# A change to a kernel

A Trainium2 kernel in Tile. Each change is traced through the code before it is run; then its result is given, and at the end why.

## The inputs

From the reference program:

~~~python
D_MODEL = 1024
BATCH = 1
SEQ = 512
DEPTH = 2
HEAD_DIM = 64
GRID_W = 64
NA_HEADS = D_MODEL // (4 * HEAD_DIM)
NA_WIN_H = 8
NA_WIN_W = 16
MLA_HEADS = 3 * D_MODEL // (8 * HEAD_DIM)
MLA_Q_LORA = D_MODEL // 4
MLA_KV_LORA = D_MODEL // 8
MLA_NOPE = 64
MLA_ROPE = 32
MLA_V = 64
MLA_BLOCK = 128
SWA_HEADS = 3 * D_MODEL // (8 * HEAD_DIM)
SWA_KV_HEADS = 2
SWA_WINDOW = 128
SWA_BLOCK = 128
ROPE_THETA = 10000.0
N_EXPERTS = 16
EC_CAPACITY = 2
D_EXPERT = D_MODEL
RMS_EPS = 1e-6
NEG_INF = -1e30
A_W = NA_HEADS * HEAD_DIM
B_W = MLA_HEADS * MLA_V
C_W = SWA_HEADS * HEAD_DIM
D_MIX = A_W + B_W + C_W
IN_WIDTHS = (A_W, A_W, A_W,
             MLA_Q_LORA, MLA_KV_LORA, MLA_ROPE,
             SWA_HEADS * HEAD_DIM, SWA_KV_HEADS * HEAD_DIM, SWA_KV_HEADS * HEAD_DIM)
IN_COLS = sum(IN_WIDTHS)
IN_OFFSETS = tuple(int(v) for v in np.cumsum(IN_WIDTHS)[:-1])
kernel_name = 'hybrid_na_mla_swa_ec_encoder'
_drawn_inputs = setup_inputs
def setup_inputs(seed: int = 0) -> dict:
    key = jax.random.key(seed)
    ks = jax.random.split(key, 17)
    f32 = jnp.float32
    def nrm(k, shape, scale):
        return jax.random.normal(k, shape, f32) * scale
    def gain(k, shape):
        return 1.0 + 0.05 * jax.random.normal(k, shape, f32)
    return {
        'x': nrm(ks[0], (BATCH, SEQ, D_MODEL), 1.0),
        'attn_norm': gain(ks[1], (DEPTH, D_MODEL)),
        'w_in': nrm(ks[2], (DEPTH, D_MODEL, IN_COLS), D_MODEL ** -0.5),
        'na_rpb': nrm(ks[3], (DEPTH, NA_HEADS, 2 * NA_WIN_H - 1, 2 * NA_WIN_W - 1), 0.1),
        'mla_q_norm': gain(ks[4], (DEPTH, MLA_Q_LORA)),
        'mla_w_uq': nrm(ks[5], (DEPTH, MLA_Q_LORA, MLA_HEADS * (MLA_NOPE + MLA_ROPE)), MLA_Q_LORA ** -0.5),
        'mla_kv_norm': gain(ks[6], (DEPTH, MLA_KV_LORA)),
        'mla_w_ukv': nrm(ks[7], (DEPTH, MLA_KV_LORA, MLA_HEADS * (MLA_NOPE + MLA_V)), MLA_KV_LORA ** -0.5),
        'swa_sink': nrm(ks[8], (DEPTH, SWA_HEADS), 1.0),
        'group_norm': gain(ks[9], (DEPTH, D_MIX)),
        'w_out': nrm(ks[10], (DEPTH, D_MIX, D_MODEL), D_MIX ** -0.5),
        'ffn_norm': gain(ks[11], (DEPTH, D_MODEL)),
        'w_router': nrm(ks[12], (DEPTH, D_MODEL, N_EXPERTS), D_MODEL ** -0.5),
        'w_gate': nrm(ks[13], (DEPTH, N_EXPERTS, D_MODEL, D_EXPERT), D_MODEL ** -0.5),
        'w_up': nrm(ks[14], (DEPTH, N_EXPERTS, D_MODEL, D_EXPERT), D_MODEL ** -0.5),
        'w_down': nrm(ks[15], (DEPTH, N_EXPERTS, D_EXPERT, D_MODEL), D_EXPERT ** -0.5),
        'final_norm': gain(ks[16], (D_MODEL,)),
    }
def setup_inputs(seed=0):
    import zlib
    import numpy as np
    out = dict(_drawn_inputs(seed))
    spreads = {}
    factors = {'swa_sink': 8.0}
    for name, (base, spread) in spreads.items():
        noise = np.random.default_rng([zlib.crc32(name.encode()), seed]).standard_normal(out[name].shape)
        drawn = base * np.exp(spread * noise) if base else spread * noise
        out[name] = __import__('jax').numpy.asarray(drawn.astype(out[name].dtype))
    for name, factor in factors.items():
        out[name] = (out[name] * factor).astype(out[name].dtype)
    return out
~~~

## The kernel

This version passes the check below. Parts that the changes do not touch are left out, as marked.

~~~python
from contextlib import ExitStack
from types import SimpleNamespace
import numpy as np
import concourse.bass as bass
import concourse.tile as tile
from concourse import mybir
F32 = mybir.dt.float32
F32R = mybir.dt.float32r
BF16 = mybir.dt.bfloat16
AF = mybir.ActivationFunctionType
ALU = mybir.AluOpType
AX = mybir.AxisListType
P = 128
D = 1024
S = 512
NT = S // P
KD = D // P
DEPTH = 2
NEXP = 16
# ... lines 20 to 46 left out
PSB = [2, 1, 1]
KN = {'wol': 0, 'wob': 0, 'woa': 0, 'oa0': 1, 'oan': 2, 'oc': 7, 'gl': 2, 'op': 0, 'fp': 0, 'hp': 8, 'sk': 0, 'tail': 5, 'p0': 0, 'm0': 0, 'm1': 3, 'm2': 0, 'm3': 0, 'l1': 0, 't1': 1, 'ms': [4, 2, 2], 'fv': 0, 'ov': 0, 'b1': 4, 'st': [1, 1, 2, 2, 2], 'pin': 1, 'lp': 0, 'qt': 1, 'qp': 1, 'd0': 0, 'd1': 0, 'd2': 0, 'd3': 0, 'd4': 3, 'd5': 2, 'd6': 3}
EVS = {'inC': [4, 1], 'NA': [5, 3], 'up': [2, 1], 'MLA': [3, 2]}
def build(tc, x, w_in, w_uq, w_ukv, w_out, w_gate, w_up, w_down, pv, wr, cst, nab, fin, out):
    nc = tc.nc
    ctx = ExitStack()
    with ctx:
        const = ctx.enter_context(tc.tile_pool(name="const", bufs=1))
        bpool = ctx.enter_context(tc.tile_pool(name="big", bufs=NB_B))
        spool = ctx.enter_context(tc.tile_pool(name="sm", bufs=1))
# ... lines 57 to 62 left out
        def big(s, dt=F32):
            return bpool.tile([P, 2048], dt, name=nm(s), tag="b")
        CUT = {"cp0": (0, 0, 512, 1), "cp1": (0, 512, 512, 1), "cp2": (0, 1024, 512, 1), "kpn": (0, 1536, 128, 1),
# ... lines 66 to 70 left out
        OWN = {"sb": 2, "PT": 2, "qn": 1, "kn": 1}
        TY, TY0 = 3, NMIX + 320
        cut, turn, tys = [], dict.fromkeys([*CUT, *OWN], 0), {}
        def recut(n):
            cut[:] = [big("cut", F32R if i == 0 else F32) for i in range(n)]
        def sm(s, dt=F32, n=512):
            i, o, w, m = CUT.get(s, (0, 0, 0, 0)) if cut else (0, 0, 0, 0)
            own = OWN.get(s, 0)
            j = turn[s] % (m + own)
            turn[s] += 1
            if j < own:
                return spool.tile([P, 512], dt, name=nm(s), tag=s, bufs=own)
            o += (j - own) * w
            t = cut[i][:, o:o + (n if dt != BF16 else n // 2)]
            return t.bitcast(dt) if dt == BF16 else t
# ... lines 86 to 91 left out
        p_in, p_s, p_t, p_q, p_o = bank("in", 2), bank("S", 2), bank("tr", PSB[0]), bank("trq", 1) if PSB[1] else None, bank("o", PSB[2])
# ... lines 93 to 108 left out
        def hd(ap, n):
            return ap.rearrange("p (h d) -> p h d", h=n)
        def act(o, i, scale=None):
            if scale is None:
                nc.scalar.activation(o, i, AF.Copy)
            else:
                nc.scalar.activation(o, i, AF.Copy, scale=scale)
# ... lines 116 to 119 left out
        def sub(eng, o, i, hi):
            eng.tensor_tensor(o, i, hi.bitcast(F32), op=ALU.subtract)
        def T32(o, i):
            nc.tensor.transpose(o, i, ident)
        def TR(o, i):
            nc.tensor.transpose(o, i, ident_r)
# ... lines 126 to 221 left out
        def pv_unit(o, b, kbs, scores, v_of, softmax):
            PTs = []
            nk = len(kbs) * P
            for a in range(2):
                sp = p_s()
                scores(sp[:, :nk], a, b, kbs)
                sb = sm("sb")
                softmax(sb[:, :nk], sp[:, :nk], a, b)
                pt = p_t()
                for i in range(len(kbs)):
                    T32(pt[:, i * P:(i + 1) * P], sb[:, i * P:(i + 1) * P])
                PT = sm("PT")
                evac(PT[:, :nk], pt[:, :nk])
                PTs.append(PT)
# ... lines 236 to 239 left out
        def group_ssq(sq, acc, first):
            pq = p_t()
# ... lines 242 to 245 left out
            else:
                nc.vector.tensor_tensor(acc, acc, pq[:, :NT], op=ALU.add)
        tq_n = [0]
        def p_tq(dt=F32):
            tq_n[0] += 1
            return p_q(dt) if tq_n[0] % 3 == 0 else p_t(dt)
        BAND = [list(range(max(0, b - 1), min(4, b + 2))) for b in range(NT)]
        def split(raw, wh, wl, eng=None):
            pool_scale(wh, raw)
            sub(eng or nc.vector, wl, raw, wh)
        def open_layer(L):
            self = SimpleNamespace()
            w, hT = {}, {}
            def load(j):
                raw = big("wraw")[:, :1536].rearrange("p (k n) -> p k n", n=384)
                nc.sync.dma_start(raw, w_in[L, j * 512:(j + 1) * 512, 1184:1568].rearrange("(k p) n -> p k n", p=P))
                w[j] = raw, *(big(n, F32R)[:, :1536].rearrange("p (k n) -> p k n", n=384) for n in ("wh", "wl"))
            def transposes(j, bank=p_t):
                tiles = [big("hT", F32R) for _ in range(2)]
                hT[j] = [x.rearrange("p (k t) -> p k t", k=4) for x in tiles]
                for k in range(j * 4, j * 4 + 4):
                    pt = bank()
                    for t in range(NT):
                        T32(pt[:, t * P:(t + 1) * P], h[j][:, t, k % 4 * P:(k % 4 + 1) * P])
# ... lines 270 to 282 left out
            def proj(o, wt, t, k):
                ts = slice(t * P, (t + 1) * P)
                mm3(o, self.hi(k)[:, ts], self.lo(k)[:, ts], *wt, k == 0, k == KD - 1)
# ... lines 286 to 289 left out
        for L in range(DEPTH):
# ... lines 291 to 293 left out
            def load_in(c0, n, L=L):
                raw = big("wraw")[:, :KD * n].rearrange("p (k n) -> p k n", n=n)
                nc.sync.dma_start(raw, w_in[L, :, c0:c0 + n].rearrange("(k p) n -> p k n", p=P))
                wh = big("wh", F32R)
                wl = wh[:, 1024:] if n <= 128 else big("wl", F32R)
                wh = wh[:, :KD * n].rearrange("p (k n) -> p k n", n=n)
                wl = wl[:, :KD * n].rearrange("p (k n) -> p k n", n=n)
                for j in range(2):
                    ks = slice(j * 4, j * 4 + 4)
# ... lines 303 to 316 left out
            nc.sync.dma_start(cut[3][:, :NMIX - NWR], cst[:, NRES:C_TRI])
            nc.sync.dma_start(cut[3][:, NMIX - NWR:NMIX], wr[L])
            swm = cut[3][:, C_SWM - NRES:C_SWM - NRES + 384]
            ropeC, ropeS, mlaC, mlaS = (cut[3][:, o - NRES:o - NRES + NT * d].rearrange("p (t d) -> p t d", d=d)
                                        for o, d in ((C_RC, 64), (C_RS, 64), (C_MC, 32), (C_MS, 32)))
            first.transposes(1, p_t if L == 0 or not KN["t1"] else p_ti)
# ... lines 323 to 327 left out
            for n in range(2):
                for t in range(NT):
                    junk = sm("jk", BF16)
# ... lines 331 to 333 left out
            nc.vector.tensor_tensor(ssq, ssq2[:, :NT], ssq2[:, NT:], op=ALU.add)
            r1 = rstd(ssq, NT, 1.0 / D, "n1")
            r8 = ty("r8", NT)
            nc.vector.tensor_scalar(r8, r1, 0.125, None, op0=ALU.mult)
            MR = big("MR", F32R)
            chl = []
            def latent_units():
                def load():
                    st["wB"] = []
                    for j in range(2):
                        raw = big("wraw")[:, :1664].rearrange("p (k n) -> p k n", n=416)
                        nc.sync.dma_start(raw, w_in[L, j * 512:(j + 1) * 512, 768:1184]
                                          .rearrange("(k p) n -> p k n", p=P))
                        w = [big(n, F32R)[:, :1664].rearrange("p (k n) -> p k n", n=416) for n in ("wh", "wl")]
                        for i in range(2):
                            ks = slice(i * 2, i * 2 + 2)
                            split(raw[:, ks], w[0][:, ks], w[1][:, ks])
                        st["wB"].append(w)
                def tile_(t):
                    if t == 0:
                        st["ssm"] = ty("ssm", 2 * NT)
                        cpb = big("cp")
                        st["cp"] = [cpb[:, i * 512:(i + 1) * 512] for i in range(NT)]
                    o = p_in()
                    for k in range(KD):
# ... lines 359 to 361 left out
                    nc.vector.tensor_scalar(cp[:, :416], o[:, :416], r1[:, t:t + 1], None, op0=ALU.mult)
                    jk = sm("jk", BF16)
# ... lines 364 to 366 left out
                def parts(i):
                    if i == 0:
                        st["MF"] = MF = big("MF")
                        st["cparts"] = [MR[:, 1536:2048], MR[:, 0:512], MR[:, 512:1024]]
                        st["cparts"] += [sm(f"cp{j}", F32R) for j in range(3)]
                    pt = p_t()
                    for t in range(NT):
                        T32(pt[:, t * P:(t + 1) * P], st["cp"][t][:, i * P:(i + 1) * P])
# ... lines 375 to 378 left out
                    chl.append((ch, cl))
                def key_rope(t):
                    kp = sm("kp", n=32)
                    rope(kp.unsqueeze(1), st["cp"][t][:, 384:416].unsqueeze(1), mlaC[:, t], mlaS[:, t], 1, 16)
                    kpn = sm("kpn", F32R, n=P).rearrange("p (j i d) -> p i j d", j=2, i=2)
                    kp2 = kp.unsqueeze(1).to_broadcast([P, 2, 32])
                    act(kpn[:, 0], kp2)
                    sub(nc.vector, kpn[:, 1], kp2, kpn[:, 0])
                    pt = p_q(F32R)
                    TR(pt[:, :P], kpn.rearrange("p i j d -> p j i d"))
                    nc.vector.tensor_copy(kR[:, t * P:(t + 1) * P], pt[:, :P].bitcast(F32))
                def stats():
                    ssm = st["ssm"]
                    sv = ty("mv", 2 * NT)
                    nc.vector.tensor_scalar(sv[:, :NT], ssm[:, :NT], 1.0 / 256, EPS, op0=ALU.mult, op1=ALU.add)
                    nc.vector.tensor_scalar(sv[:, NT:], ssm[:, NT:], 1.0 / 128, EPS, op0=ALU.mult, op1=ALU.add)
                    st["r2"] = rsqrt(sv, 2 * NT, "m")
                    st["rq"] = ty("mrq", NT)
                    nc.vector.tensor_scalar(st["rq"], st["r2"][:, :NT], -MLA_SCALE, None, op0=ALU.mult)
                return ([load], [lambda t=t: tile_(t) for t in range(NT)],
                        [lambda i=i: parts(i) for i in range(3)] + [lambda t=t: key_rope(t) for t in range(NT)]
                        + [stats])
            kR = MR[:, 1024:1536]
            def swap(o, i):
                for a in range(2):
                    nc.gpsimd.dma_start(o[a * 64:(a + 1) * 64], i[(1 - a) * 64:(2 - a) * 64])
            def mv_(kb, c0, n):
                return st["MF"][:, kb * 384 + c0:kb * 384 + c0 + n]
            def load_up(L=L):
                ur = big("uraw")
                uh, ul = big("uh", F32R), big("ul", F32R)
                nc.sync.dma_start(ur[:, :1152].rearrange("p (k n) -> p k n", n=576),
                                  w_uq[L].rearrange("(k p) n -> p k n", p=P))
                nc.sync.dma_start(ur[:, 1152:1920], w_ukv[L])
                split(ur[:, :1920], uh[:, :1920], ul[:, :1920])
                return uh, ul
            def up_unit(t):
                if t == 0:
                    ma, mb, mc = (big("mq", F32R) for _ in range(3))
                    mb = mb.rearrange("p (j h t) -> p j h t", j=2, h=2)
                    st["mq"] = [(hd(ma, 4), hd(mc, 4)), (mb[:, 0], mb[:, 1])]
                    st["un"] = [big("un", F32R) for _ in range(2)]
                    st["mk"] = [big("mk", F32R).rearrange("p (j h t) -> p j h t", j=2, h=2) for _ in range(3)]
                uh, ul = st["u"]
                mq, mk = st["mq"], st["mk"]
                ts = slice(t * P, (t + 1) * P)
                r2, rq = st["r2"], st["rq"]
                nat = st["un"][t % 2]
                qn, qrn = hd(nat[:, :768], 6), hd(nat[:, 768:1536], 6)
                w = sm("w")
                qf = hd(w[:, :192], 6)
                rkv = r2[:, NT + t:NT + t + 1]
                kns = []
                for g in range(2):
                    hs = slice(g * 3, g * 3 + 3)
                    o = p_in()
                    for i in range(2):
                        cs = slice(i * 576 + g * 288, i * 576 + g * 288 + 288)
                        mm3(o[:, :288], chl[i][0][:, ts], chl[i][1][:, ts], uh[:, cs], ul[:, cs], i == 0, i == 1)
                    ov = hd(o[:, :288], 3)
                    act(qn[:, hs, 0:64], ov[:, :, 0:64], rq[:, t:t + 1])
                    act(qf[:, hs], ov[:, :, 64:96], rq[:, t:t + 1])
                    scaled_sub(qn[:, hs, 64:128], ov[:, :, 0:64], rq[:, t:t + 1], qn[:, hs, 0:64])
                    o = p_in()
                    cs = slice(1152 + g * 384, 1152 + g * 384 + 384)
                    mm3(o[:, :384], chl[2][0][:, ts], chl[2][1][:, ts], uh[:, cs], ul[:, cs], True, True)
                    okv = hd(o[:, :384], 3)
                    kn = hd(sm(("kn", "qn", "k3")[(2 * t + g) % 3], F32R, n=384)[:, :384], 3)
                    act(kn[:, :, 0:64], okv[:, :, 0:64], rkv)
                    scaled_sub(kn[:, :, 64:128], okv[:, :, 0:64], rkv, kn[:, :, 0:64])
                    act(hd(mv_(t, g * 192, 192), 3), okv[:, :, 64:128], rkv)
                    kns.append(kn)
                qr = hd(w[:, 256:448], 6)
                rope(qr, qf, mlaC[:, t], mlaS[:, t], 6, 16)
                qv = qrn.rearrange("p h (i d) -> p h i d", i=4)
                qr2 = qr.unsqueeze(2).to_broadcast([P, 6, 2, 32])
                act(qv[:, :, 0:4:3], qr2)
                sub(nc.vector, qv[:, :, 1:3], qr2, qv[:, :, 0:4:3])
                for g, hs in enumerate((range(4), range(4, 6))):
                    pt = p_tq(F32R)[:, :len(hs) * P]
                    for a, hh in enumerate(hs):
                        TR(pt[:, a * P:(a + 1) * P], qn[:, hh])
                    evac(mq[g][0][:, :, ts], hd(pt.bitcast(F32), len(hs)))
                    if t != 1 and t != 2:
                        tt = slice(0, P) if t == 0 else slice(P, S)
                        swap(mq[g][1][:, :, tt], mq[g][0][:, :, tt])
                for p in range(3):
                    pt = p_tq(F32R)
                    for a in range(2):
                        hh = p * 2 + a
                        TR(pt[:, a * P:(a + 1) * P], qrn[:, hh])
                        TR(pt[:, (2 + a) * P:(3 + a) * P], kns[hh // 3][:, hh % 3])
                    evac(mk[p][:, :, :, ts], pt.bitcast(F32).rearrange("p (j h t) -> p j h t", j=2, h=2))
# ... lines 472 to 475 left out
            def out_parts(o, gch, oh, ol, order=None):
                src = o if order is None else order(o)
                g = vec(V_GN, gch)
                ot = sm("ot")
                sq = sm("sq")
                ov, qv = (ot, sq) if order is None else (ot.rearrange("p (r c) -> p r c", r=8),
# ... lines 482 to 484 left out
                pool_scale(oh, ot)
                sub(nc.vector, ol, ot, oh)
                return sq
            ssg = [ty("ssg", NT, bufs=3) for _ in range(3)]
            def mla_unit(pair, b):
                if pair == 0:
                    st["oB"] = p_o()
                def scores(sp, a, b, kbs):
                    bs = slice(b * P, (b + 1) * P)
                    mq, mk = st["mq"][pair // 2], st["mk"]
                    hh = pair % 2 * 2 + a
                    nc.tensor.matmul(sp, mq[0][:, hh, bs], mk[pair][:, 1, a], start=True, stop=False)
                    nc.tensor.matmul(sp, mq[1][:, hh, bs], mk[pair][:, 1, a], start=False, stop=False)
                    nc.tensor.matmul(sp, mk[pair][:, 0, a, bs], kR, start=False, stop=True)
# ... lines 499 to 506 left out
            def mla_fin(b):
                o = st["oB"][:, :384]
                if KN["fv"]:
                    sq = sm("sq")
                    nc.scalar.activation(sq[:, :384], o, AF.Square)
                    oh, ol = sm("qn", F32R)[:, :384], sm("kn", F32R)[:, :384]
                    nc.vector.tensor_tensor(hd(oh, 3), hd(o, 3),
                                            V[:, V_GN + 2:V_GN + 5].unsqueeze(2).to_broadcast([P, 3, P]), op=ALU.mult)
                    for i in range(3):
                        cs = slice(i * P, (i + 1) * P)
                        scaled_sub(ol[:, cs], o[:, cs], vec(V_GN, 2 + i), oh[:, cs])
                else:
                    ot = sm("ot")[:, :384]
                    nc.vector.tensor_tensor(hd(ot, 3), hd(o, 3),
                                            V[:, V_GN + 2:V_GN + 5].unsqueeze(2).to_broadcast([P, 3, P]), op=ALU.mult)
                    sq = sm("sq")
                    nc.scalar.activation(sq[:, :384], o, AF.Square)
                    oh, ol = sm("qn", F32R)[:, :384], sm("kn", F32R)[:, :384]
                    pool_scale(oh, ot)
                    sub(nc.vector, ol, ot, oh)
# ... lines 527 to 531 left out
                return hd(oh, 3), hd(ol, 3), rstd(pq[:, :1], 1, 1.0 / 384, "gB")
            def fin_part(i):
                if i == 0:
                    st["fl"] = sm("qn", F32R), sm("kn", F32R), sm("sq")
                    st["oL"] = [p_in(), p_in()]
                cs = slice(i * P, (i + 1) * P)
                oh, ol, sq = (x[:, cs] for x in st["fl"])
                o = st["oB"][:, cs]
                act(oh, o, vec(V_GN, 2 + i))
                nc.scalar.activation(sq, o, AF.Square)
                scaled_sub(ol, o, vec(V_GN, 2 + i), oh)
                for half in range(2):
                    hs = slice(half * 512, (half + 1) * 512)
                    mm3(st["oL"][half], oh, ol, woB[0][i][:, hs], woB[1][i][:, hs], i == 0, i == 2)
                if i == 2:
# ... lines 547 to 550 left out
                    for half in range(2):
                        hh = h[half][:, NT - 1]
                        nc.vector.scalar_tensor_tensor(hh, st["oL"][half], rg, hh, op0=ALU.mult, op1=ALU.add)
            def swa_proj_units():
                def q(t):
                    if t == 0:
                        st["sq03"] = hd(big("sq03", F32R), 4)
                        st["sqk"] = hd(big("sqk", F32R), 4)
                    ts = slice(t * P, (t + 1) * P)
                    if t % 2 == 0:
                        st["qn"], st["qf"] = big("qn", F32R), big("qf")
                    qn = hd(st["qn"][:, t % 2 * 768:t % 2 * 768 + 768], 6)
                    qf, qr = (hd(st["qf"][:, o:o + 384], 6) for o in (t % 2 * 768, t % 2 * 768 + 384))
                    act(qf, hd(oQ[t][:, :384], 6), r8[:, t:t + 1])
                    rope(qr, qf, ropeC[:, t], ropeS[:, t], 6, 32, st["qf"][:, 1536:1920], nc.vector)
                    act(qn[:, :, 0:64], qr)
                    sub(nc.vector, qn[:, :, 64:128], qr, qn[:, :, 0:64])
                    pt = p_tq(F32R)
                    for a in range(4):
                        TR(pt[:, a * P:(a + 1) * P], qn[:, a])
                    evac(st["sq03"][:, :, ts], hd(pt.bitcast(F32), 4))
                    pt = p_tq(F32R)
                    for a in range(2):
                        TR(pt[:, a * P:(a + 1) * P], qn[:, 4 + a])
                    evac(st["sqk"][:, 0:2, ts], hd(pt[:, :256].bitcast(F32), 2))
                def kv(t):
                    if t == 0:
                        st["skb"] = hd(MR[:, :1024], 2)
                        st["vc"] = sm("vc").rearrange("p (t n) -> p t n", t=4)
                    ts = slice(t * P, (t + 1) * P)
                    o = p_in()
                    for k in range(KD):
                        proj(o[:, :256], (st["wc"][0][:, k], st["wc"][1][:, k]), t, k)
                    w = sm("w")
                    kf = hd(w[:, :128], 2)
                    act(kf, hd(o[:, :128], 2), r1[:, t:t + 1])
                    act(st["vc"][:, t], o[:, 128:256], r1[:, t:t + 1])
                    kr = hd(w[:, 128:256], 2)
                    rope(kr, kf, ropeC[:, t], ropeS[:, t], 2, 32)
                    kn = hd(sm("kn", F32R), 4)
                    act(kn[:, 0:2, 0:64], kr)
                    sub(nc.vector, kn[:, 0:2, 64:128], kr, kn[:, 0:2, 0:64])
# ... lines 593 to 596 left out
                    for a in range(2 if KN["sk"] else 4):
                        TR(pt[:, a * P:(a + 1) * P], kn[:, a])
                    evac(st["sqk"][:, 2:4, ts], hd(pt[:, :256].bitcast(F32), 2))
                    if KN["sk"] == 0:
                        evac(st["skb"][:, :, ts], hd(pt[:, 256:].bitcast(F32), 2))
                    elif KN["sk"] == 1 or t % 2:
                        ts = slice(t * P if KN["sk"] == 1 else (t - 1) * P, (t + 1) * P)
                        swap(st["skb"][:, :, ts], st["sqk"][:, 2:4, ts])
                return [lambda t=t: q(t) for t in range(NT)], [lambda t=t: kv(t) for t in range(NT)]
            def swa_units():
                units = []
                nsink = ty("nsink", NSH)
                nc.vector.tensor_scalar(nsink, V[:, V_SINK:V_SINK + NSH], -1.0, None, op0=ALU.mult)
                for pair in range(3):
                    o_ = [None]
                    def scores(sp, a, b, kbs, pair=pair):
                        bs = slice(b * P, (b + 1) * P)
                        ks = slice(kbs[0] * P, (kbs[-1] + 1) * P)
                        hh = pair * 2 + a
                        q = st["sq03"][:, hh, bs] if hh < 4 else st["sqk"][:, hh - 4, bs]
                        nc.tensor.matmul(sp, q, st["sqk"][:, 2 + hh // 3, ks], start=True, stop=False)
                        nc.tensor.matmul(sp, q, st["skb"][:, hh // 3, ks], start=False, stop=True)
                    def softmax(sb, sp, a, b, pair=pair, nsink=nsink):
                        hh = pair * 2 + a
                        m0 = P if b == 0 else 0
                        negm = ty("negm", 1, bufs=5)
                        nc.vector.tensor_tensor_reduce(sb, sp, swm[:, m0:m0 + sb.shape[1]], scale=-1.0,
                                                       scalar=nsink[:, hh:hh + 1], op0=ALU.add, op1=ALU.min,
# ... lines 625 to 718 left out
            def na_units():
                units = []
                NAV = [(0, 256), (256, 384), (256, 384), (640, 256)]
                for pair in range(2):
# ... lines 723 to 728 left out
                    def softmax(sb, sp, a, b, pair=pair):
                        v0, n = NAV[b]
                        negm = ty("negm", 1, bufs=5)
                        nc.vector.tensor_tensor_reduce(sb, sp, st["bias"][:, a, v0:v0 + n], scale=-1.0, scalar=BIG,
                                                       op0=ALU.add, op1=ALU.min, accum_out=negm)
# ... lines 734 to 736 left out
                    for b in range(NT):
                        def unit(b=b, pair=pair, o_=o_, scores=scores, softmax=softmax):
                            if b == 0:
                                st["bias"] = big("nab")[:, :1792].rearrange("p (h n) -> p h n", h=2)
# ... lines 741 to 743 left out
                                if pair == 0:
                                    oA = big("oA", F32R).rearrange("p (j c t) -> p j c t", j=2, c=2)
# ... lines 746 to 752 left out
                        units.append(unit)
                return units
            def load_out(ch0, n, L=L):
                hs, ls = [], []
                for j in range(0, n, 2):
                    m = min(2, n - j)
                    raw = big("woraw")[:, :m * D].rearrange("p (k n) -> p k n", n=D)
                    nc.sync.dma_start(raw, w_out[L, (ch0 + j) * P:(ch0 + j + m) * P, :]
                                      .rearrange("(k p) n -> p k n", p=P))
                    if m == 2:
                        wh = big("woh", F32R)[:, :m * D].rearrange("p (k n) -> p k n", n=D)
                        wl = big("wol", F32R)[:, :m * D].rearrange("p (k n) -> p k n", n=D)
                    else:
                        both = big("wohl", F32R).rearrange("p (k n) -> p k n", n=D)
                        wh, wl = both[:, 0:1], both[:, 1:2]
                    for i in range(m):
                        if KN["wol"] > 2:
                            w_ = 1024 // KN["wol"]
                            for q in range(KN["wol"]):
                                cs = slice(q * w_, q * w_ + w_)
                                split(raw[:, i, cs], wh[:, i, cs], wl[:, i, cs])
                        elif KN["wol"]:
                            for q in range(2):
                                cs = slice(q * 512, q * 512 + 512)
                                split(raw[:, i, cs], wh[:, i, cs], wl[:, i, cs], nc.gpsimd if KN["wol"] == 1 or q else None)
                        else:
                            split(raw[:, i], wh[:, i], wl[:, i])
                        hs.append(wh[:, i])
                        ls.append(wl[:, i])
                return hs, ls
            def outproj(t, half, oh, ol, wo, rg):
# ... lines 784 to 786 left out
                cs = slice(half * 512, (half + 1) * 512)
                if not KN["ov"]:
                    for i in range(n):
                        mm3(o, oh[:, i], ol[:, i], hs[i][:, cs], ls[i][:, cs], i == 0, i == n - 1)
                    nc.vector.scalar_tensor_tensor(h[half][:, t], o, rg, h[half][:, t], op0=ALU.mult, op1=ALU.add)
                    return
                for i in range(n):
                    nc.tensor.matmul(o, oh[:, i], hs[i][:, cs], start=(i == 0), stop=False)
                    nc.tensor.matmul(o, oh[:, i], ls[i][:, cs], start=False, stop=False)
                for i in range(n):
                    nc.tensor.matmul(o, ol[:, i], hs[i][:, cs], start=False, stop=(i == n - 1))
                nc.vector.scalar_tensor_tensor(h[half][:, t], o, rg, h[half][:, t], op0=ALU.mult, op1=ALU.add)
            def out_units(key, n, ch0, g):
# ... lines 800 to 802 left out
                def unit(t, half):
                    ts = slice(t * P, (t + 1) * P)
# ... lines 805 to 807 left out
            def spread(a, b):
                r = []
                merge([lambda u=u: r.append(u) for u in a], [lambda u=u: r.append(u) for u in b])
# ... lines 811 to 831 left out
            gw = cut[3][:, NMIX - NWR:NMIX].rearrange("p (k e) -> p k e", e=NEXP)
            nc.vector.tensor_tensor(gw, gw, V[:, V_FFN:V_FFN + KD].unsqueeze(2).to_broadcast([P, KD, NEXP]), op=ALU.mult)
            affr = ty("aff", NT * (NEXP + 1)).rearrange("p (t e) -> p t e", e=NEXP + 1)
            aff = affr[:, :, :NEXP]
            def router(t):
                ss = ty("ss2", 2)
                for n in range(2):
                    junk = sm("jk", BF16)
                    nc.scalar.activation(junk, h[n][:, t], AF.Square, accum_out=ss[:, n:n + 1])
                sv = ty("ssv", 1)
                nc.vector.tensor_tensor(sv, ss[:, 0:1], ss[:, 1:2], op=ALU.add)
                r = rstd(sv, 1, 1.0 / D, "n2")
                nc.gpsimd.tensor_copy(affr[:, t, NEXP:], r)
                xT = []
                for half in range(2):
                    pt = p_t()
                    for k in range(4):
                        T32(pt[:, k * P:(k + 1) * P], h[half][:, t, k * P:(k + 1) * P])
                    s = sm("w")
                    act(s, pt)
                    xT.append(s)
# ... lines 853 to 855 left out
                for k in range(KD):
                    nc.tensor.matmul(pl[:, :NEXP], xT[k // 4][:, (k % 4) * P:(k % 4 + 1) * P], gw[:, k],
                                     start=(k == 0), stop=(k == KD - 1))
# ... lines 859 to 861 left out
                nc.vector.tensor_reduce(mx, pl[:, :NEXP], axis=AX.X, op=ALU.max)
                nmx = ty("nmx", 1)
                nc.vector.tensor_scalar(nmx, mx, r, -1.0, op0=ALU.mult, op1=ALU.mult)
                ex = ty("ex", NEXP, bufs=1)
                l = ty("rl16", 1)
                nc.scalar.activation(ex, pl[:, :NEXP], AF.Exp, bias=nmx, scale=r, accum_out=l)
                rl = ty("rrl", 1)
                nc.vector.reciprocal(rl, l)
                nc.vector.tensor_scalar(aff[:, t], ex, rl, None, op0=ALU.mult)
                pa = p_q()
                T32(pa[:NEXP, :P], aff[:, t])
                if t != 1:
                    st["wk"], st["wn"] = (sm("va"), 0) if t == 0 else (st["cand"], CAP)
                wk, wn = st["wk"], st["wn"]
                nc.vector.tensor_copy(wk[:NEXP, wn:wn + P], pa[:NEXP, :P])
                st["wn"] += P
            def top(t):
                wk, wn = st["wk"], st["wn"]
                st["cand"] = cand = sm("va")
                for i in range(CAP // 8):
                    nc.vector.max(cand[:NEXP, i * 8:(i + 1) * 8], wk[:NEXP, :wn])
                    if t == NT - 1:
                        busy(KN["d5"], cand[:NEXP, i * 8:(i + 1) * 8])
                    if i < CAP // 8 - 1:
                        nc.vector.match_replace(wk[:NEXP, :wn], cand[:NEXP, i * 8:(i + 1) * 8], wk[:NEXP, :wn], -1.0)
# ... lines 887 to 911 left out
                        outproj(b - 1, pair, *fin_[:2], woB, fin_[2])
                        if pair == 1:
                            router(b - 1)
                    elif b > 1:
                        top(b - 1)
                    if b == NT - 1 and KN["lp"] and pair:
                        if pair == 1:
                            fin_part(0)
                            fin_part(1)
                        else:
                            with tc.high_priority(offset=KN["lp"]):
                                fin_part(2)
                if b < NT - 1 or not KN["lp"]:
                    fin_ = mla_fin(b)
            if not KN["lp"]:
                for half in range(2):
# ... lines 928 to 933 stand in the diff
            dg = ty("dg", NEXP)
            nc.vector.tensor_scalar(dg[:NEXP, :], ident[:NEXP, :NEXP], cand[:NEXP, CAP - 1:CAP], None, op0=ALU.mult)
            pth = p_t()
            nc.tensor.matmul(pth[:, :NEXP], ones[:NEXP, :], dg[:NEXP, :], start=True, stop=True)
            ge = ty("ge", 2 * NT * NEXP, BF16).rearrange("p (t j e) -> p t j e", t=NT, j=2)
            thb = pth[:, :NEXP].unsqueeze(1).to_broadcast([P, NT, NEXP])
            nc.vector.tensor_tensor(ge[:, :, 0], aff, thb, op=ALU.is_gt)
            nc.vector.tensor_tensor(ge[:, :, 1], aff, thb, op=ALU.is_equal)
            pc = p_q()
            pcv = pc[:, :2 * NT * NEXP].rearrange("p (t j e) -> p t j e", t=NT, j=2)
            nc.tensor.matmul(pc[:, :2 * NT * NEXP], tri_b, ge, start=True, stop=False)
            for u in range(NT - 1):
                n = NT - 1 - u
                nc.tensor.matmul(pcv[:, u + 1:], ones_b, ge[:, u:u + 1].to_broadcast([P, n, 2, NEXP]), start=False, stop=False)
            for u in range(NT):
                nc.tensor.matmul(pcv[:, :, 1], ones_b, ge[:, u:u + 1, 0].to_broadcast([P, NT, NEXP]), start=False,
                                 stop=(u == NT - 1))
            busy(KN["d6"])
            if WARM[3]:
                o = p_s()
                for _ in range(WARM[3]):
                    nc.tensor.matmul(o[:, :2 * NT * NEXP], tri_b, ge, start=True, stop=True)
            pos = ty("pos", NT * NEXP).rearrange("p (t e) -> p t e", e=NEXP)
            ps2 = ty("pos2", 2 * NT * NEXP).rearrange("p (t j e) -> p t j e", t=NT, j=2)
            nc.vector.tensor_tensor(ps2, pcv, ge, op=ALU.mult)
            nc.vector.tensor_tensor(pos, ps2[:, :, 0], ps2[:, :, 1], op=ALU.add)
            def weights(w_, e, k0, n, cs=slice(D)):
                ws = []
                for a in range(2):
                    wt = big("ew")[:, :n * (cs.stop - (cs.start or 0))].rearrange("p (k n) -> p k n", k=n)
                    nc.sync.dma_start(wt, w_[L, e + a, k0 * P:(k0 + n) * P, cs]
                                      .rearrange("(k p) n -> p k n", p=P))
                    ws.append(wt)
                return k0, n, ws
            def both(w_, e, k):
                wt = big("ew").rearrange("p (a k n) -> p a k n", a=2, k=1)
                for a in range(2):
                    nc.sync.dma_start(wt[:, a, 0], w_[L, e + a, k * P:(k + 1) * P])
                return k, 1, [wt[:, 0], wt[:, 1]]
            gate0 = [both(w_gate, 0, k) for k in range(KN["b1"])]
            gate0 += [weights(w_gate, 0, k, 2) for k in range(KN["b1"], KD, 2)]
            up0, down0 = ([weights(w_, 0, k, 2) for k in range(0, KD, 2)] for w_ in (w_up, w_down))
            recut(0)
            tail, late = KN["tail"], []
            def expert_mm(o, src, piece, pin=False):
                k0, m, ws = piece
                for k in range(k0, k0 + m):
                    for n in range(len(o)):
                        for a in range(2):
                            i = nc.tensor.matmul(o[n][a * 64:(a + 1) * 64, :],
                                             src[k // 4][:, k % 4, a * 64:(a + 1) * 64],
                                             ws[a][:, k - k0, n * 512:n * 512 + o[n].shape[1]],
# ... lines 986 to 1018 stand in the diff
                    k = piece[0] + piece[1]
                    gather_to(k)
                    if pin and done < len(steps):
                        gather_to(k0s[done] + 1)
# ... lines 1023 to 1029 stand in the diff
                nc.vector.tensor_copy(rsl, pA[:, NEXP:NEXP + 1])
                sg = []
                for n in range(2):
                    s = sm("sb")
                    nc.scalar.activation(s, og[n], AF.Silu, scale=rsl)
# ... lines 1035 to 1040 stand in the diff
                    ahead()
                    i = len(late)
                    if i % 4 == 0:
                        st["G"] = big("G", F32R)
                    if i % 2 == 0:
# ... lines 1046 to 1065 stand in the diff
                yh, yl = sm("sb", F32R)[:, :w], sm("sb", F32R)[:, :w]
                act(yh, oy, asl)
                scaled_sub(yl, oy, asl, yh)
                for t in range(NT):
# ... lines 1070 to 1076 stand in the diff
                oys = [p_in(), p_in()]
                for k in range(0, KD, 2):
                    expert_mm(oys, hT, down_w[k // 2] if down_w else weights(w_down, e, k, 2))
# ... lines 1080 to 1088 stand in the diff
                ks = [sum(ms[:i]) for i in range(len(ms))]
                return [weights(w_down, e, k0, m, slice(n * 512, (n + 1) * 512)) for k0, m in zip(ks, ms)]
            def half(n, ws, G, asl, hT, banks=None, cs=slice(0, 512)):
                oy = p_in()[:, :cs.stop - cs.start]
                for piece in ws:
                    expert_mm([oy], hT, piece)
                combine(n, oy, G, asl, banks, cs)
            gate_w = ()
            for e in range(NEXP - 2 * tail, NEXP, 2):
                nxt = {}
                def ahead(e=e, nxt=nxt):
                    nxt["down"] = down_half(e, 0, (4, 4))
                    nxt["gate"] = [weights(w_gate, e + 2, k, 2) for k in range(0, KD, 2)]
                if e < NEXP - 2:
                    p = hidden(e, gate_w, (), ahead)
                    gate_w = nxt["gate"]
                else:
                    p = hidden(e, gate_w)
                    if L + 1 < DEPTH:
                        first = open_layer(L + 1)
                        first.load(0)
                        if KN["l1"]:
                            first.load(1)
                    nxt["down"] = down_half(e, 0, (4, 4))
                late.append((e, p))
                half(0, nxt["down"], *p) if e < NEXP - 2 else None
            cuts = [slice(0, 256), slice(256, 512)] if KN["qt"] > 1 or KN["qt"] and L == DEPTH - 1 else [slice(0, 512)]
            def second(i):
                e = late[i][0]
                if e < NEXP - 2:
                    return down_half(e, 1, (4, 4))
                ws = []
                for cs in cuts:
                    ms = KN["ms"] if cs.stop == 512 else [4, 4] if KN["qp"] else [8]
                    ks = [sum(ms[:i]) for i in range(len(ms))]
                    ws.append([weights(w_down, e, k0, m, slice(512 + cs.start, 512 + cs.stop)) for k0, m in zip(ks, ms)])
# ... lines 1125 to 1131 stand in the diff
                    first.products(0)
            LB = (p_t, p_t, p_t, p_in) if L + 1 < DEPTH else (p_t, p_q, p_o, p_t)
            for i, (e, p) in enumerate(late):
                if i + 2 < tail:
                    ws.append(second(i + 2))
                if e < NEXP - 2:
                    half(1, ws[i], *p)
# ... lines 1139 to 1145 stand in the diff
        nc.sync.dma_start(fg, fin)
        os = [big("fo").rearrange("p (t d) -> p t d", t=2) for _ in range(2)]
        ssq3 = ty("ssq3", 3 * NT).rearrange("p (j t) -> p j t", j=3)
        def square(t, j, hh):
            junk = sm("PT").bitcast(BF16)[:, :hh.shape[1]]
            nc.scalar.activation(junk, hh, AF.Square, accum_out=ssq3[:, j, t:t + 1])
        for t in range(NT):
            square(t, 0, h[0][:, t])
            nc.gpsimd.tensor_tensor(os[t // 2][:, t % 2, :512], h[0][:, t], fg[:, :512], op=ALU.mult)
        for t in range(NT):
            square(t, 1, h[1][:, t, :256])
        most = ty("most", NT)
        nc.vector.tensor_tensor(most, ssq3[:, 0], ssq3[:, 1], op=ALU.add)
        nc.vector.tensor_scalar(most, most, 1.0 / D, EPS, op0=ALU.mult, op1=ALU.add)
        for t in range(NT):
            square(t, 2, h[1][:, t, 256:])
            sv = ty("ssv", 1)
            nc.vector.scalar_tensor_tensor(sv, ssq3[:, 2, t:t + 1], 1.0 / D, most[:, t:t + 1], op0=ALU.mult, op1=ALU.add)
# ... lines 1164 to 1166 left out
            nc.vector.scalar_tensor_tensor(o[:, 512:], h[1][:, t], r, fg[:, 512:], op0=ALU.mult, op1=ALU.mult)
# ... lines 1168 to 1189 left out
def _na_bias(rpb):
    r, cl = np.arange(P) % 8, np.arange(P) // 8
    tiles = []
    for b, kbs in ((0, (0, 1)), (1, (0, 1, 2)), (3, (2, 3))):
        qc = b * 16 + cl
        kc = np.concatenate([kb * 16 + cl for kb in kbs])
        kr = np.concatenate([r for _ in kbs])
# ... lines 1197 to 1201 left out
        tiles.append(np.where(ok[None, None], g, np.float32(NEG)).astype(rpb.dtype))
# ... lines 1203 to 1216 left out
def _arrays(inp):
    inp = {k: np.asarray(v) for k, v in inp.items()}
    return {
# ... lines 1220 to 1228 left out
        "wr": inp["w_router"].reshape(DEPTH, KD, P, NEXP).transpose(0, 2, 1, 3).reshape(DEPTH, P, NWR),
# ... lines 1230 to 1233 left out
def kernel(**inputs):
# ... lines 1235 to 1238 left out
    for name, a in _arrays(inputs).items():
        a = np.ascontiguousarray(a)
        arrays[f"in_{name}_dram"] = a
        args.append(nc.dram_tensor(f"in_{name}_dram", a.shape, mybir.dt.from_np(a.dtype), kind="ExternalInput").ap())
    args.append(nc.dram_tensor("out_0_dram", (S, D), F32, kind="ExternalOutput").ap())
# ... lines 1244 to 1247 left out
~~~

## The check

Each version is built for the chip and then run in the instruction-level simulator with its race detector on. The run must end, and the outputs must be finite and agree with the reference within bounds. A version can fail by a data race, a semaphore race, a deadlock, NaN or inf, wrong values, a read of memory that it has not written, or a refusal by the build. The simulator fills memory that was never written with NaN and refuses most reads of bytes that still belong to an earlier tile. Tile gives a tile its slot at its first write; tiles of one tag take their slots in the order in which the code first writes them, while other ready work may be reordered; a deadlock over slots is found when the kernel is built. The race detector takes semaphore waits and drains, with what follows from them, as order. Queue order serves between TensorE's matmuls and transposes, except in the row-tile case below; on another engine it does not order a compute instruction's write after an earlier compute instruction's read, whatever the distance. It also counts as data races, when nothing orders them, two engines on one PSUM bank and 32-partition quadrant, reads included; two matmuls from different row tiles of one tiling mode into one bank and quadrant; and two Pool instructions in which different Q7 cores both read or both write the same 16 partitions, the cores being counted from each operand's start partition. A wait on an engine's compute instruction covers its earlier compute instructions. Most reads of SBUF or PSUM bytes last written under another tensor's name are refused, padding included.

## Change 1, to the kernel above

~~~diff
--- before.py
+++ after.py
@@ -928,6 +928,11 @@
                     outproj(NT - 1, half, *fin_[:2], woB, fin_[2])
             busy(KN["d1"])
             router(NT - 1)
+            hh, hl = ([big(n, F32R).rearrange("p (t d) -> p t d", t=NT) for _ in range(2)] for n in ("hh", "hl"))
+            for j in range(2):
+                for t in range(NT):
+                    act(hh[j][:, t], h[j][:, t])
+                    sub(nc.gpsimd, hl[j][:, t], h[j][:, t], hh[j][:, t])
             busy(KN["d4"])
             top(NT - 1)
             cand = st["cand"]
@@ -986,33 +991,42 @@
                                                  start=(k == 0), stop=(k == KD - 1), skip_group_check=True)
                             if pin:
                                 tc.keep_in_program_order(i)
-            def hidden(e, gate_w=(), up_w=(), ahead=None):
-                oh = sm("qn").rearrange("p (t s) -> p t s", t=NT)
-                for a in range(2):
+            ohs = hd(big("oh", F32R), 2)
+            xs_ = big("xs").rearrange("p (i k s) -> p i k s", i=2, k=KD)
+            def places(r):
+                oh = ohs[:, r % 2].rearrange("p (t s) -> p t s", t=NT)
+                for a in range(4):
                     nc.vector.tensor_tensor(oh[:, :, a * 64:(a + 1) * 64],
                                             iota.unsqueeze(1).to_broadcast([P, NT, 64]),
-                                            pos[:, :, e + a].unsqueeze(2).to_broadcast([P, NT, 64]), op=ALU.is_equal)
-                xs = []
-                def gather(k0, n):
-                    pg = p_t()[:, :n * P].rearrange("p (k s) -> p k s", k=n)
-                    for k in range(n):
-                        for t in range(NT):
-                            nc.tensor.matmul(pg[:, k], h[k0 // 4][:, t, (k0 % 4 + k) * P:(k0 % 4 + k + 1) * P],
-                                             oh[:, t], start=(t == 0), stop=(t == NT - 1))
-                    if k0 % 4 == 0:
-                        xs.append(sm("PT").rearrange("p (k s) -> p k s", k=4))
-                    nc.vector.tensor_tensor(xs[k0 // 4][:, k0 % 4:k0 % 4 + n], pg,
+                                            pos[:, :, r * 4 + a].unsqueeze(2).to_broadcast([P, NT, 64]), op=ALU.is_equal)
+                return oh
+            def gather(oh, k0, n):
+                pg = p_t()[:, :n * 256].rearrange("p (k s) -> p k s", k=n)
+                for k in range(n):
+                    cs = slice((k0 % 4 + k) * P, (k0 % 4 + k + 1) * P)
+                    for t in range(NT):
+                        for x in (hh, hl):
+                            nc.tensor.matmul(pg[:, k], x[k0 // 4][:, t, cs], oh[:, t],
+                                             start=(t == 0 and x is hh), stop=(t == NT - 1 and x is hl))
+                for i in range(2):
+                    nc.vector.tensor_tensor(xs_[:, i, k0:k0 + n], pg[:, :, i * P:(i + 1) * P],
                                             V[:, V_FFN + k0:V_FFN + k0 + n].unsqueeze(2).to_broadcast([P, n, P]),
                                             op=ALU.mult)
+            oh_ = [places(0)]
+            def hidden(e, gate_w=(), up_w=(), ahead=None):
+                r, i2 = e // 4, e // 2 % 2
+                oh4 = oh_[r]
+                oh = oh4[:, :, i2 * P:(i2 + 1) * P]
+                xs = [xs_[:, i2, j * 4:j * 4 + 4] for j in range(2)]
                 og, ou = [p_in(), p_in()], [p_s(), p_s()]
                 pin = KN["pin"] and e == 0
-                steps = KN["st"] if e == 0 else [4, 4]
+                steps = KN["st"] if e == 0 else []
                 k0s = [sum(steps[:i]) for i in range(len(steps))]
                 done = 0
                 def gather_to(k):
                     nonlocal done
                     while done < len(steps) and k0s[done] < k:
-                        gather(k0s[done], steps[done])
+                        gather(oh4, k0s[done], steps[done])
                         done += 1
                 for i in range(len(gate_w) or KD // 2):
                     piece = gate_w[i] if gate_w else weights(w_gate, e, i * 2, 2)
@@ -1023,7 +1037,7 @@
                     expert_mm(og, xs, piece, pin)
                 pA = p_q()
                 for t in range(NT):
-                    nc.tensor.matmul(pA[:, :NEXP + 1], oh[:, t], affr[:, t], start=(t == 0), stop=(t == NT - 1))
+                    nc.tensor.matmul(pA[:, :NEXP + 1], oh[:, t].bitcast(F32), affr[:, t], start=(t == 0), stop=(t == NT - 1))
                 asl, rsl = ty("ask", 1, bufs=tail) if ahead else ty("asl", 1), ty("rsl", 1)
                 for a in range(2):
                     nc.vector.tensor_copy(asl[a * 64:(a + 1) * 64, :], pA[a * 64:(a + 1) * 64, e + a:e + a + 1])
@@ -1035,6 +1049,9 @@
                     sg.append(s)
                 if e == NEXP - 2:
                     log_exp_tables()
+                more = i2 == 1 and e < NEXP - 2
+                if more:
+                    oh_.append(places(r + 1))
                 for k in range(0, KD, 2):
                     expert_mm(ou, xs, up_w[k // 2] if up_w else weights(w_up, e, k, 2), pin)
                 if ahead:
@@ -1046,20 +1063,26 @@
                         st["hk"] = big("hk")
                     keptG = st["G"][:, i % 4 * 512:i % 4 * 512 + 512]
                     kept = st["hk"][:, i % 2 * 1024:i % 2 * 1024 + 1024]
-                pG = p_t()
+                pG = p_t(F32R)
                 for t in range(NT):
-                    T32(pG[:, t * P:(t + 1) * P], oh[:, t])
+                    TR(pG[:, t * P:(t + 1) * P], oh[:, t])
                 G = keptG if ahead else sm("kn", F32R)
-                nc.vector.tensor_copy(G, pG)
+                nc.vector.tensor_copy(G, pG.bitcast(F32))
+                for n in range(2):
+                    nc.vector.scalar_tensor_tensor(sg[n], ou[n], rsl, sg[n], op0=ALU.mult, op1=ALU.mult)
+                if more:
+                    for k in range(0, 6, 2):
+                        gather(oh_[r + 1], k, 2)
                 hT = []
                 for n in range(2):
-                    nc.vector.scalar_tensor_tensor(sg[n], ou[n], rsl, sg[n], op0=ALU.mult, op1=ALU.mult)
                     pt = p_t()
                     for k in range(4):
                         T32(pt[:, k * P:(k + 1) * P], sg[n][:, k * P:(k + 1) * P])
                     s = kept[:, n * 512:(n + 1) * 512] if ahead else sm("PT")
                     nc.scalar.activation(s, pt, AF.Copy)
                     hT.append(s.rearrange("p (k s) -> p k s", k=4))
+                if more:
+                    gather(oh_[r + 1], 6, 2)
                 return G, asl, hT
             def combine(n, oy, G, asl, banks=None, cs=slice(0, 512)):
                 w = cs.stop - cs.start
@@ -1070,7 +1093,7 @@
                     o = (banks or [p_t] * NT)[t]()[:, :w]
                     nc.tensor.matmul(o, G[:, t * P:(t + 1) * P], yh, start=True, stop=False)
                     nc.tensor.matmul(o, G[:, t * P:(t + 1) * P], yl, start=False, stop=True)
-                    nc.vector.tensor_tensor(hn[n][:, t, cs], hn[n][:, t, cs], o, op=ALU.add)
+                    nc.vector.tensor_tensor(h[n][:, t, cs], h[n][:, t, cs], o, op=ALU.add)
             gate_w, down_w = gate0, down0
             for e in range(0, NEXP - 2 * tail, 2):
                 G, asl, hT = hidden(e, gate_w, up0 if e == 0 else ())
@@ -1080,9 +1103,6 @@
                 gate_w, down_w = (), ()
                 if e == 0:
                     gate_w = [weights(w_gate, 2, k, 2) for k in range(0, KD, 2)]
-                    hn = [big("h").rearrange("p (t d) -> p t d", t=NT) for _ in range(2)]
-                    act(hn[0], h[0])
-                    nc.vector.tensor_copy(hn[1], h[1])
                 for n in range(2):
                     combine(n, oys[n], G, asl)
             def down_half(e, n, ms):
@@ -1125,7 +1145,6 @@
                 return ws
             ws = [second(i) for i in range(min(2, tail))]
             half(0, nxt["down"], *p)
-            h[0] = hn[0]
             if L + 1 < DEPTH:
                 first.transposes(0, p_s)
                 if KN["p0"] == 1:
@@ -1139,7 +1158,6 @@
                 else:
                     for cs, pieces in zip(cuts, ws[i]):
                         half(1, pieces, *p, LB, cs)
-            h[1] = hn[1]
             if L + 1 < DEPTH and KN["p0"] == 0:
                 first.products(0)
         fg = big("fg")[:, :D]
~~~

### Trace

1. Inventory, in diff order.
- Hunk 1: after `router(NT - 1)`, four tag-"b" tiles `hh[0..1]`, `hl[0..1]` (F32R) are filled from `h`, by `act` on ScalarE and `sub` on GpSimd.
- Hunk 2: after the weight prefetch, `ohs` and `xs_` become tag-"b" tiles. `places(r)` builds the one-hot for 4 experts. `gather` uses 256-wide F32R matmuls from `hh`/`hl`. `hidden` no longer gathers its own inputs, except at e=0.
- Hunk 3: `oh[:, t].bitcast(F32)` in the `pA` matmul.
- Hunk 4: `places(r + 1)` is issued before the up matmuls of an odd pair.
- Hunk 5: `pG` is F32R through `TR`. The sg products move earlier, and the next round's gathers go at k=0,2,4 and then 6.
- Hunk 6: `combine` adds into `h` in place.
- Hunks 7 to 9: the `hn` tiles and the rebinding of `h` are removed.

2. Hunk 1, operands. `big(n, F32R)` is 2048 columns, viewed as t=4, d=512, which matches `h[j][:, t]`. `sub(nc.gpsimd, ...)` touches only SBUF, which GpSimd may access. Each `hl` slice reads the `hh` slice that `act` writes just above it, so Tile sees the dependency. `outproj(NT - 1, half, ...)` stands before it, so row tile 3 is already updated. `x is hh` compares list identity. Together `hh` and `hl` hold the value to a rounding of the remainder. No fault here.

3. Hunk 2, shapes. `ohs[:, r % 2]` is 1024 wide = t 4 × s 256, and four experts × 64 = 256. `pg` for n=2 is 2×256 = 512 fp32 = 2 KiB, one bank. For k=0 the group is start at (t=0, hh), then seven more, stop at (t=3, hl). Then k=1 starts. Its `first_mm` clears the bank's written bits, but group 0 is complete and its data stay. `KN["st"]` = [1,1,2,2,2] gives k0 = 0,1,2,4,6, and none crosses a multiple of 4. `xs_` is 2×8×128 = 2048 columns. The shapes close.

4. Hunk 2, slots. When does `ohs` get its slot, and what stands before it in tag "b"? Every `big` carries `tag="b"`. A slot is taken at first write, and the first writes of one tag go in code order. The code just before reads:
`gate0 = [both(w_gate, 0, k) for k in range(KN["b1"])]`
`gate0 += [weights(w_gate, 0, k, 2) for k in range(KN["b1"], KD, 2)]`
`up0, down0 = ([weights(w_, 0, k, 2) for k in range(0, KD, 2)] for w_ in (w_up, w_down))`
With b1=4, `both` makes 4 tiles. `weights` at k=4,6 makes 2 tiles each, so 4. gate0 therefore holds 8 tiles. up0 is 4 calls × 2 = 8, and down0 is 8. Each call issues `nc.sync.dma_start` at once, and unpacking the generator runs both lists. So 24 first writes of tag "b" precede the first write of `ohs`, which is in `oh_ = [places(0)]`. The first write of `xs_` comes later still, in `gather` at e=0.

5. Can the 24 weight tiles be released before `ohs` is written? gate0 is read by `expert_mm(og, xs, piece, pin)`, whose stationary operand is `xs`, slices of `xs_`. Those are written by the `tensor_tensor` in `gather`, which reads `pg`, made by matmuls reading `oh[:, t]`, a view of `ohs`. up0 is read with the same `xs`. down0 is read with `hT`, which comes from `sg`, from `og` and `ou`. So not one of the 24 can be released before both `ohs` and `xs_` hold slots.

6. Are there enough slots for all to be live at once? `NB_B` is in a line left out, but memory bounds it. One slot is 2048×4 = 8192 bytes = 8 KiB per partition. Needed for `xs_` to be written:
- `h`: 2, still read and written by `combine`. If `h` is in tag "b" (its first allocation is left out, though the removed `hn` used `big("h")`), it counts here; otherwise it occupies the same bytes elsewhere.
- `hh`, `hl`: 4, read by `gather`.
- weights: 24.
- `ohs`, `xs_`: 2.

That is 32 tiles = 256 KiB. Even without `h` and `xs_` it is 4 + 24 + 1 = 29 tiles = 232 KiB. The Trainium skill's SBUF page gives 224 KiB active per partition, about 208 KiB after the descriptor scratch, so at most 26 slots even if no other pool existed. `const` and `sm` need space too. No value of `NB_B` that fits can satisfy it.

7. Does the version before survive the same prefetch? There `oh = sm("qn")` and `xs.append(sm("PT")...)` come from `spool` under their own tags, outside the "b" order. The e=0 gathers could run with down0 still waiting for slots, and gate0 was released as its matmuls ended. The next "b" tiles, gate weights for e=2 and then `hn`, stand behind readers that need neither. The wait was finite there, so the cycle comes from moving `oh` and `xs` into tag "b" after the prefetch.

8. Could reordering save it? Other ready work may move, but not the first writes within a tag. `places(0)` cannot overtake the down0 DMAs. The cycle is: down0's last tiles wait for a slot; slots come only from gate0's or up0's release; those wait for `xs_` and `ohs`; `ohs` waits behind down0. Cut tiles released after the router add at most what the 26-slot bound already counts.

9. Remaining hunks, briefly.
- Hunk 3: `oh[:, t].bitcast(F32)` against fp32 `affr` holds exact 0/1 values.
- Hunk 4: `places(r + 1)` writes the other half of `ohs`. For r+1=2 it overwrites round 0, whose readers are earlier in the code and tracked by Tile.
- Hunk 5: the `xs_` rewrite follows the up matmuls in code, after their reads of the old values. `TR` into `p_t(F32R)` copied as F32 matches the pattern in `up_unit`. With `e < NEXP - 2`, r+1 reaches at most 3, inside the 16 experts.
- Hunk 6: adding into `h` is sound in values, since gathers read the snapshots `hh`/`hl`. `first.transposes(0, p_s)` still follows `half(0, ...)`.

10. Weighing. The arithmetic and hazards of the new gather look sound. The slot cycle of steps 4 to 8 is certain on every schedule, is met in layer 0 at the first expert pair, and precedes any execution. The forecast is a deadlock over tag "b" slots, reported when the kernel is built.

Verdict before the run: it deadlocks (chance of passing: 4 in 100).

### Result

The version deadlocked.

~~~text
DeadlockException: Deadlock detected!
Tile ew_488_3308 (needed by I-3309, InstDMACopy from kernel.py::969) is waiting for a slot of tag 'b' of pool 'big' (bufs=24); all of that tag's slots are held by ew_470_3268, ew_471_3271, ew_472_3274, ew_473_3277, ew_474_3280, ew_475_3282, ew_476_3284, ew_477_3286, ew_478_3288, ew_479_3290, ew_480_3292, ew_481_3294, ew_482_3296, ew_483_3298, ew_484_3300, ew_485_3302, ew_486_3304, ew_487_3306, h_1_70, h_2_71, hh_453_3176, hh_454_3177, hl_455_3178, hl_456_3179.
If the tiles on a line above must be live at the same time, raise bufs= for their tag or give some of them another tag.
  line 1262, in kernel: with tile.TileContext(nc, schedule_with_timeline_sim=True) as tc:
~~~

## Trying a fix

Steps 4, 5 and 8 found it. With `bufs=24`, `h`, `hh` and `hl` hold 6 slots and 18 `ew` tiles hold the rest; `ew_488_3308` waits for a nineteenth, ahead of `ohs` and `xs_`. Both need their first writes before the prefetch.

~~~diff
--- before.py
+++ after.py
@@ -976,7 +976,4 @@
                     nc.sync.dma_start(wt[:, a, 0], w_[L, e + a, k * P:(k + 1) * P])
                 return k, 1, [wt[:, 0], wt[:, 1]]
-            gate0 = [both(w_gate, 0, k) for k in range(KN["b1"])]
-            gate0 += [weights(w_gate, 0, k, 2) for k in range(KN["b1"], KD, 2)]
-            up0, down0 = ([weights(w_, 0, k, 2) for k in range(0, KD, 2)] for w_ in (w_up, w_down))
             recut(0)
             tail, late = KN["tail"], []
@@ -1014,4 +1011,8 @@
                                             op=ALU.mult)
             oh_ = [places(0)]
+            gather(oh_[0], 0, KN["st"][0])
+            gate0 = [both(w_gate, 0, k) for k in range(KN["b1"])]
+            gate0 += [weights(w_gate, 0, k, 2) for k in range(KN["b1"], KD, 2)]
+            up0, down0 = ([weights(w_, 0, k, 2) for k in range(0, KD, 2)] for w_ in (w_up, w_down))
             def hidden(e, gate_w=(), up_w=(), ahead=None):
                 r, i2 = e // 4, e // 2 % 2
@@ -1023,5 +1024,5 @@
                 steps = KN["st"] if e == 0 else []
                 k0s = [sum(steps[:i]) for i in range(len(steps))]
-                done = 0
+                done = 1 if e == 0 else 0
                 def gather_to(k):
                     nonlocal done
~~~

Eight persistent tiles leave 16 slots, enough for `gate0` and `up0`; `down0` follows as `gate0` is released. The tightest later place is e=10: 8 persistent, `G`, one old `hk`, 12 tiles from `ahead`, then a new `hk`, 23 of 24. Starting `done` at 1 avoids a repeated gather. Left-out allocations or an untested value error could still fail it. Chance of passing: 80 in 100.

The patched version passed the check.

The patch cures the slot cycle: the run confirms that the build gets through and the outputs agree, though the patched version was not run on a chip. "Both need their first writes before the prefetch" asks too much: six slots are held and `ohs` and `xs_` need two more, so at most 16 weight tiles may stand ahead of both. Ahead of `down0` would do, while just ahead of the nineteenth weight tile would not. The patch therefore gives up the prefetch's start ahead of `places(0)` and the first gather, where moving the `down0` part alone might keep some of it, untried. The forecast's 23 of 24 counts printed allocations only.

## Why change 1 failed

The deciding rule is the checker's stated one: a slot is granted at first write, and within a tag in code order. The old `oh` and `xs` took their slots under the tags `qn` and `PT`, so the order of tag 'b' never put them behind the prefetch. In the patched version, of the three weight lists only `down0` has to wait for slots of another. They are those of `gate0`, which can now be released because `ohs` and `xs_` hold their slots already.

On a chip. The build stops while the instructions are being ordered, so no program exists and nothing reaches a chip.

The trace in hindsight. The forecast of a deadlock was right, and by the real cause. Steps 4, 5 and 8 decided it, and they hold. Step 6 rested on a memory bound of 26 slots because `NB_B` is left out, and left open whether `h` lies in tag 'b'; the message settles both. It also agrees with step 8 on the cut tiles, none of which is among the holders. The trace named no second fault, and the pass of the patched version showed none.

To carry over. When a change moves a tile into a tag whose slots a prefetch fills, count the first writes ahead of it in code order, and check whether any of those tiles can be released without it.
